# A change to a kernel

A Trainium2 kernel in raw Bass for eight cores. Each change is traced through the code before it is run; then its result is given, and at the end why.

## The inputs

From the reference program:

~~~python
D_MODEL = 1024
BATCH = 8
SEQ = 4096
DEPTH = 1
DA_HEADS = 4
DA_V_DIM = D_MODEL // (2 * DA_HEADS)
DA_HEAD_DIM = DA_V_DIM // 2
A_QK = DA_HEADS * 2 * DA_HEAD_DIM
A_V = DA_HEADS * DA_V_DIM
Q_BLOCK = 128
GLA_HEADS = 4
GLA_DV = D_MODEL // (2 * GLA_HEADS)
GLA_DK = GLA_DV // 2
B_QK = GLA_HEADS * GLA_DK
B_V = GLA_HEADS * GLA_DV
GLA_GATE_RANK = 16
GLA_TAU = 16.0
GLA_CHUNK = 64
RMS_EPS = 1e-6
SPLITS = (A_QK, A_QK, A_V, A_V,
          B_QK, B_QK, B_V, B_V, GLA_GATE_RANK,
          D_MODEL, D_MODEL)
D_IN = sum(SPLITS)
kernel_name = 'hybrid_diffattn_gla_gated_merge'
def setup_inputs(seed: int = 0) -> dict:
    key = jax.random.key(seed)
    ks = jax.random.split(key, 16)
    L = DEPTH
    nrm = jax.random.normal
    f32 = jnp.float32
    return {
        'x': nrm(ks[0], (BATCH, SEQ, D_MODEL), f32),
        'g_pre': 1.0 + 0.05 * nrm(ks[1], (L, D_MODEL), f32),
        'w_in': nrm(ks[2], (L, D_MODEL, D_IN), f32) * D_MODEL ** -0.5,
        'lam_q1': 0.1 * nrm(ks[3], (L, DA_HEAD_DIM), f32),
        'lam_k1': 0.1 * nrm(ks[4], (L, DA_HEAD_DIM), f32),
        'lam_q2': 0.1 * nrm(ks[5], (L, DA_HEAD_DIM), f32),
        'lam_k2': 0.1 * nrm(ks[6], (L, DA_HEAD_DIM), f32),
        'g_sub_a': 1.0 + 0.05 * nrm(ks[7], (L, DA_V_DIM), f32),
        'w_alpha': nrm(ks[8], (L, GLA_GATE_RANK, B_QK), f32) * GLA_GATE_RANK ** -0.5,
        'b_alpha': 0.1 * nrm(ks[9], (L, B_QK), f32),
        'g_sub_b': 1.0 + 0.05 * nrm(ks[10], (L, GLA_DV), f32),
        'w_up_a': nrm(ks[11], (L, A_V, D_MODEL), f32) * A_V ** -0.5,
        'w_up_b': nrm(ks[12], (L, B_V, D_MODEL), f32) * B_V ** -0.5,
        'w_out': nrm(ks[13], (L, D_MODEL, D_MODEL), f32) * D_MODEL ** -0.5,
        'g_post': 1.0 + 0.05 * nrm(ks[14], (L, D_MODEL), f32),
    }
~~~

## The kernel

This version passes the check below. Parts that the changes do not touch are left out, as marked.

~~~python
import math
from contextlib import ExitStack
import numpy as np
import ml_dtypes
import concourse.bass as bass
import concourse.mybir as mybir
from concourse.bass_utils import run_bass_kernel_spmd
F32 = mybir.dt.float32
BF16 = mybir.dt.bfloat16
AF = mybir.ActivationFunctionType
ALU = mybir.AluOpType
AX = mybir.AxisListType
S = 4096
D = 1024
T = 512
NT = S // T
DIN = 5648
EPS = 1e-6
LAM_INIT = 0.8 - 0.6 * math.exp(-0.3 * 0)
SLOPES = [2.0 ** (-8.0 * (h + 1) / 4) for h in range(4)]
C_QA, C_KA, C_VA, C_ZA, C_QB, C_VB, C_ZB, C_LR, C_GA, C_GB = 0, 512, 1024, 1536, 2048, 2560, 3072, 3584, 3600, 4624
W_QA, W_KA, W_VA, W_ZA, W_QK, W_VB, W_ZB, W_G, W_U, W_O = 0, 1, 2, 3, 4, 5, 6, 7, 11, 13
PLAIN_COL = {W_QA: C_QA, W_KA: C_KA, W_VA: C_VA, W_ZA: C_ZA, W_QK: C_QB, W_VB: C_VB, W_ZB: C_ZB}
NCHUNK = 15
EXP_SHIFT = 20.0
NORM_LIMIT = 134.0
TURN_X = lambda t: t >= 2
TURN_K = lambda t: t >= 1
TURN_B = lambda t: t >= 1
TURN_A = lambda t: 1 <= t < NT - 1
REACH = [int((104.0 + 2 * 137.0 / 8 + 127 * s) / (128 * s)) for s in SLOPES]
ENGS = ("pe", "act", "dve", "pool", "sp")
SEM_LAT = 0.15
class _Buf:
    __slots__ = ("pool", "seq", "i", "users", "left", "before")
    def __init__(self, pool, seq):
        self.pool = pool
        self.seq = seq
        self.i = None
        self.users = []
        self.left = 0
        self.before = ()
class _Op:
    __slots__ = ("eng", "alts", "fn", "deps", "bufs", "is_dma", "sem", "val", "needs_inc", "prio", "idx", "mode", "atom", "table",
                 "stream", "pre", "nleft", "succ", "start", "fin", "ready", "nbytes")
class _Prog:
    def __init__(self):
        self.ops = []
        self.last_writer = {}
        self.readers = {}
        self.stream = None
        self.work = {}
        self.early_key = None
        self.pools, self.fifo, self.made, self.given, self.base, self.limit = {}, {}, {}, {}, {}, {}
    def pool(self, name, n, fifo=True, early=0):
        self.pools[name] = [None] * (n + early)
        self.base[name] = n
        self.limit[name] = None
        self.fifo[name] = fifo
        self.made[name] = 0
        self.given[name] = 0
    def close(self, name):
        self.limit[name] = self.made[name]
    def at(self, *stream):
        self.stream = stream
    def buf(self, pool):
        self.made[pool] += 1
        return _Buf(pool, self.made[pool] - 1)
    def op(self, alts, fn, reads=(), writes=(), dma=None, nbytes=0, mode=None, atom=None, claim=(), after=(), table=None):
        o = _Op()
        o.alts, o.fn, o.eng = alts, fn, None
        o.is_dma, o.nbytes = dma is not None, nbytes
        o.sem, o.val, o.needs_inc = dma, 0, o.is_dma
        o.idx, o.mode, o.atom, o.table = len(self.ops), mode, atom, table
        o.stream = self.stream
        o.prio = self.work.get(o.stream, 0.0)
        if "pe" in alts:
            self.work[o.stream] = o.prio + alts["pe"][0]
        o.succ, o.start, o.fin, o.ready = [], 0.0, 0.0, 0.0
        deps = {}
        for k in reads:
            w = self.last_writer.get(k)
            if w is not None:
                deps[w.idx] = (w, 0)
        for k in writes:
            for r in self.readers.get(k, ()):
                deps.setdefault(r.idx, (r, 1))
            w = self.last_writer.get(k)
            if w is not None and deps.get(w.idx, (w, 9))[1] != 0:
                deps[w.idx] = (w, 2)
        deps.pop(o.idx, None)
        o.deps = list(deps.values())
        pre = {}
        for k in after:
            for r in self.readers.get(k, ()):
                pre[r.idx] = r
            w = self.last_writer.get(k)
            if w is not None:
                pre[w.idx] = w
        o.pre = [r for i, r in pre.items() if i not in deps]
        o.bufs = []
        if self.early_key is not None and any(
                isinstance(b, _Buf) and b.pool in ("w", "xa", "hb") for b in [k[0] if isinstance(k, tuple) else k for k in list(reads) + list(writes)]):
            self.readers.setdefault("vxdone", []).append(o)
            self.readers.setdefault("xrdone", []).append(o)
            self.readers.setdefault("ytdone", []).append(o)
        for k in list(reads) + list(writes) + list(claim):
            b = k[0] if isinstance(k, tuple) else k
            if isinstance(b, _Buf) and b not in o.bufs:
                o.bufs.append(b)
                b.users.append(o)
                b.left += 1
        for k in reads:
            self.readers.setdefault(k, []).append(o)
        for k in writes:
            self.last_writer[k] = o
            self.readers[k] = []
        self.ops.append(o)
        return o
    def schedule(self):
        ops = self.ops
        free = dict.fromkeys(ENGS, 0.0)
        avail = {e: [] for e in ENGS}
        pools = self.pools
        dma_free = 0.0
# ... lines 126 to 128 left out
        atoms = {}
        for o in ops:
            b, e = o.stream[:2]
            o.prio = b + (e - b) * o.prio / max(self.work.get(o.stream, 0.0), 0.01)
            o.nleft = len(o.deps) + len(o.pre)
            for d, _ in o.deps:
                d.succ.append(o)
            for d in o.pre:
                d.succ.append(o)
            if o.atom is not None:
                atoms[o.atom] = atoms.get(o.atom, 0) + 1
        for o in ops:
            if o.nleft == 0:
                for e in o.alts:
                    avail[e].append(o)
        order = []
        def place(pool):
            best, bt = None, 0.0
            late = self.limit[pool] is not None and self.given[pool] >= self.limit[pool]
            for i, b in enumerate(pools[pool][:self.base[pool]] if late else pools[pool]):
                if b is None:
                    return i, 0.0
                if b.left == 0:
                    t = max(u.fin for u in b.users) + SEM_LAT
                    if best is None or t < bt:
                        best, bt = i, t
            return best, bt
        while len(order) < len(ops):
            best = None
            placed = {}
            for e in ENGS:
                ef = free[e]
                for o in avail[e]:
                    if e == "pe" and lock is not None and o.atom != lock:
                        continue
                    st = o.ready if o.ready > ef else ef
                    if best is not None and st > best[0]:
                        continue
                    if len(o.alts) > 1 and any(max(o.ready, free[a]) + o.alts[a][0] < st + o.alts[e][0] for a in o.alts):
                        continue
                    ok = True
                    for b in o.bufs:
                        if b.i is None:
                            if self.fifo[b.pool] and b.seq != self.given[b.pool]:
                                ok = False
                                break
                            if b.pool not in placed:
                                placed[b.pool] = place(b.pool)
                            i, t = placed[b.pool]
                            if i is None:
                                ok = False
                                break
                            st = max(st, t)
                        else:
                            for u in b.before:
                                if u.fin + SEM_LAT > st:
                                    st = u.fin + SEM_LAT
                    if not ok:
                        continue
                    key = (st, o.prio, o.idx)
                    if best is None or key < best[:3]:
                        best = (st, o.prio, o.idx, o, e)
            if best is None: self.report(avail)
            assert best is not None, ("stuck", len(order), [(e, [x.idx for x in avail[e]][:5]) for e in ENGS])
            st, _, _, o, e = best
            for b in o.bufs:
                if b.i is None:
                    i, _t = place(b.pool)
                    old = pools[b.pool][i]
                    b.before = list(old.users) if old is not None else ()
                    b.i = i
                    pools[b.pool][i] = b
                    self.given[b.pool] += 1
                if b.before:
                    o.deps.extend((u, 1) for u in b.before)
                b.left -= 1
            for a in o.alts:
                avail[a].remove(o)
            occ, tail = o.alts[e]
            if e == "pe" and o.mode != pe_mode:
                st += 0.1
                pe_mode = o.mode
            if e == "act" and o.table is not None and o.table != table:
                st += 1.29
                table = o.table
            o.eng, o.start = e, st
            free[e] = st + occ
            if o.is_dma:
                dma_free = max(dma_free, free[e]) + o.nbytes / 300e3
                o.fin = dma_free + 1.8
            else:
                o.fin = free[e] + tail
            if e == "pe" and o.atom is not None:
                if lock is None:
                    lock, lock_left = o.atom, atoms[o.atom]
                lock_left -= 1
                if lock_left == 0:
                    lock = None
            order.append(o)
            for s in o.succ:
                s.nleft -= 1
                if s.nleft == 0:
                    r = 0.0
                    for d, _ in s.deps:
                        if d.eng == "pe" and "pe" in s.alts:
                            t = d.start
                        elif "pe" in s.alts:
                            t = d.fin + 0.11
                        else:
                            t = d.fin + SEM_LAT
                        r = max(r, t)
                    s.ready = r
                    for a in s.alts:
                        avail[a].append(s)
        self.ops = order
        self.span = max(o.fin for o in order)
    def report(self, avail):
        for nm, bs in self.pools.items():
            print(nm, [(b.seq, b.left, b.users[0].idx) if b else None for b in bs], "given", self.given[nm])
        for e in ENGS:
            for x in avail[e][:5]:
                print(e, x.idx, [(b.pool, b.seq, b.i) for b in x.bufs])
    def bodies(self, sem_of):
        ops = self.ops
        def waits(o, d, kind):
            if d.is_dma or d.eng != o.eng:
                return True
            return o.eng in ("act", "dve", "pool")
        for o in ops:
            for d, kind in o.deps:
                if not d.is_dma and waits(o, d, kind):
                    d.needs_inc = True
        cnt = dict.fromkeys(ENGS, 0)
        dcnt = {}
        for o in ops:
            if o.is_dma:
                name = o.sem()
                dcnt[name] = dcnt.get(name, 0) + 16
                o.sem, o.val = sem_of(name), dcnt[name]
            elif o.needs_inc:
                cnt[o.eng] += 1
                o.sem, o.val = sem_of(o.eng), cnt[o.eng]
        known = {e: {} for e in ENGS}
        at_issue = {}
        waits_of = {}
        for n, o in enumerate(ops):
            kn = known[o.eng]
            need = []
            for d in sorted((d for d, kind in o.deps if waits(o, d, kind)), key=lambda d: -at_issue[d.idx][0]):
                if kn.get(id(d.sem), 0) >= d.val:
                    continue
                need.append((d.sem, d.val))
                for k, v in at_issue[d.idx][1].items():
                    if kn.get(k, 0) < v:
                        kn[k] = v
                kn[id(d.sem)] = max(kn.get(id(d.sem), 0), d.val)
            waits_of[o.idx] = need
            at_issue[o.idx] = (n, dict(kn) if o.needs_inc else None)
        def make(eng_name):
            my_ops = [o for o in ops if o.eng == eng_name]
            def body(e):
                for o in my_ops:
                    need = {}
                    for sem, v in waits_of[o.idx]:
                        need[id(sem)] = (sem, max(v, need.get(id(sem), (None, 0))[1]))
                    for sem, v in need.values():
                        e.wait_ge(sem, v)
                    ins = o.fn(e)
                    if o.needs_inc and ins is not None:
                        ins.then_inc(o.sem, 16 if o.is_dma else 1)
            return body
        return {eng_name: make(eng_name) for eng_name in ENGS}
def _pe(n):
    return {"pe": (max(n / 2400.0 + 0.0025, 0.025), 0.17)}
def _dve(n, rate=1.0, scalars=0):
    return (0.068 + 0.06 * scalars + n / rate / 960.0, 0.095)
def _act(n, psum=False):
    return ((0.051 if psum else 0.093) + n / 1200.0, 0.115)
def _pool(n):
    return (0.25 + n / 350.0, 0.05)
def _build(ntiles=NT):
    nc = bass.Bass("TRN2", target_bir_lowering=False, dynamic_dma_scratch_size=1024)
    def din(name, shape, dt=F32):
        return nc.dram_tensor(name, shape, dt, kind="ExternalInput").ap()
# ... lines 313 to 324 left out
    out = nc.dram_tensor("out", [S, D], F32, kind="ExternalOutput").ap()
    wsc = nc.dram_tensor("wsc", [NCHUNK, 128, 4096], BF16).ap()
    with ExitStack() as es:
        def SB(name, shape, dt):
            return es.enter_context(nc.sbuf_tensor("sb_" + name, shape, dt))
        def PSM(name, shape, dt):
            return es.enter_context(nc.psum_tensor("ps_" + name, shape, dt))
        KT = SB("KT", [128, 4, S], BF16)
        V = SB("V", [128, 4 * NT, 4, 130], BF16)
        NW = 3
        NWX = 2
        vx = V[:, 2 * NT:4 * NT, :, :].rearrange("p g h c -> p (g h c)")
        wbuf = [SB(f"wbuf{i}", [128, 4096], BF16) for i in range(NW)] + [vx[:, i * 4096:(i + 1) * 4096] for i in range(NWX)]
        wlr = SB("wlr", [128, 8, 32], BF16)
        walpha = SB("walpha", [128, 256], BF16)
        xr = [SB(f"xr{i}", [128, 1024], F32) for i in range(2)]
        xa = [SB(f"xa{i}", [128, 1024], F32) for i in range(2)] + xr
        hT = [SB(f"hT{i}", [128, 8, T], BF16) for i in range(2)]
        QT = [SB(f"QT{i}", [128, 4, T], BF16) for i in range(2)]
# ... lines 344 to 350 left out
        NTMP = 5
# ... lines 352 to 365 left out
        NPT = 4
        PT = [SB(f"PT{i}", [128, 2, T], BF16) for i in range(NPT)]
        NO = 4
# ... lines 369 to 383 left out
        NST = 4
        statA, statF, statB, statE = ([SB(f"stat{c}{i}", [128, 12], F32) for i in range(NST)] for c in "AFBE")
        lamv = tmp[0][:, 0:256]
        lamt = tmp[0][:, 256:384]
        wlr_st = tmp[1][:, 0:128].rearrange("p (kc c) -> p kc c", kc=8)
        walpha_st = tmp[1][:, 128:384]
        NSTG = 8
        stg = [KT[:, i // 2, 2048 + (i % 2) * 1024:2048 + (i % 2 + 1) * 1024].bitcast(F32) for i in range(NSTG)]
        sqk = SB("sqk", [128, 2, T], BF16)
        block2 = SB("block2", [128, 2, 32], BF16)
        ones = SB("ones", [128, 128], BF16)
        norm = SB("norm", [128, NT + 2], F32)
        okay = SB("okay", [128, 1], BF16)
        flag = SB("flag", [128, 1], mybir.dt.int32)
        qk = PSM("qk", [128, 4, 512], F32)
        acc = [PSM(f"acc{i}", [128, 512], F32) for i in range(2)]
        NPG = 2
        pg = [PSM(f"pg{i}", [128, 512], F32) for i in range(NPG)]
        def program(tag, near):
            P = _Prog()
            for nm, n in (("pg", NPG), ("w", NW), ("xa", 2), ("xr", 2), ("hb", 2), ("tmp", NTMP), ("PT", NPT), ("oaf", NO), ("otmp", 2),
                          ("statA", NST), ("statF", NST), ("statB", NST), ("statE", NST), ("stg", NSTG), ("gatedB", 2)):
                P.pool(nm, n, nm not in ("pg", "tmp"), {"w": NWX, "xa": 2, "hb": 4}.get(nm, 0))
            sems = {}
            def sem_of(name):
                if name not in sems:
                    sems[name] = es.enter_context(nc.semaphore(f"s{tag}_{name}"))
                return sems[name]
            for nm in ENGS:
                sem_of(nm)
            for nm in (["cst0", "cst1", "cst2"] + [f"stg{i}" for i in range(NSTG)] + [f"wld{i}" for i in range(NW + NWX)] + [f"wst{i}" for i in range(NW + NWX)]
                       + [f"xa{i}" for i in range(4)] + [f"xr{i}" for i in range(2)] + [f"sxr{i}" for i in range(2)] + [f"sxa{i}" for i in range(2)] + ["ko0", "ko1"]
                       + [f"th{i}" for i in range(6)] + ["tk0", "tk1", "tb0", "tb1"] + [f"ta{i}" for i in range(4)]):
                sem_of(nm)
            def ptr(b):
                return pg[b.i][:, :].bitcast(BF16).rearrange("p (n c) -> p n c", c=128)
            def load(fn_out, src, sem, writes, nbytes, reads=()):
                return P.op({"sp": (0.38, 0.0)}, lambda e: e.dma_start(out=fn_out(), in_=src), reads=reads, writes=writes, dma=sem,
                            nbytes=nbytes)
            def copy(out_f, in_f, reads, writes, n, psum=True, bf_in=False, engs=("dve", "act")):
                alts = {}
                if "dve" in engs:
                    alts["dve"] = _dve(n, (2.0 if bf_in else 1.0) if psum else 2.0)
                if "act" in engs:
                    alts["act"] = _act(n, psum)
                if "pool" in engs:
                    alts["pool"] = _pool(n)
                def fn(e):
                    if e is nc.scalar:
                        return e.activation(out=out_f(), in_=in_f(), func=AF.Copy)
                    return e.tensor_copy(out=out_f(), in_=in_f())
                return P.op(alts, fn, reads=reads, writes=writes)
            def turn(out_f, in_f, reads, writes, sem, nbytes):
                return P.op({"sp": (0.6, 0.0)}, lambda e: e.dma_start_transpose(out=out_f(), in_=in_f()), reads=reads, writes=writes, dma=sem,
                            nbytes=2 * nbytes)
            def mm(out_f, lhsT, rhs, start, stop, n, reads, writes, mode="full", atom=None, claim=(), after=(), **kw):
                lf = lhsT if callable(lhsT) else (lambda: lhsT)
                rf = rhs if callable(rhs) else (lambda: rhs)
                return P.op(_pe(n), lambda e: e.matmul(out=out_f(), lhsT=lf(), rhs=rf(), start=start, stop=stop, **kw),
                            reads=reads, writes=writes, mode=mode, atom=atom, claim=claim, after=after)
            def transpose(out_f, in_f, reads, writes, after=()):
                return P.op(_pe(128), lambda e: e.transpose(out=out_f(), in_=in_f(), identity=ident[:]), reads=list(reads) + ["ident"],
                            writes=writes, mode="full", after=after)
            consts = ((ident[:], ident_d, "ident", 0), (smalls[:], smalls_d, "smalls", 0),
                      (eft[:], ef_d, "eft", 1), (lamv, lamv_d, "lamv", 1), (tri4[:], tri_d, "tri4", 1),
                      (rmask[:], rmask_d, "rmask", 1), *((walpha_st[32 * j:32 * j + 16, :], w_alpha, f"wast{j}", 1) for j in range(4)),
                      (wlr_st, w_in[:, C_LR:C_LR + 16].rearrange("(kc p) c -> p kc c", p=128), "wlrst", 1), (gpost[:], gpost_d, "gpost", 2))
            for n in range(3):
                P.at((-3, -0.95, -0.3)[n], 0)
                keys = []
                for dst, src, key, m in consts:
                    if m == n:
                        load(lambda dst=dst: dst, src, lambda n=n: f"cst{n}", [key], 60000)
                        keys.append(key)
                for k in keys:
                    P.last_writer[k] = P.ops[-1]
            P.at(-0.95, 0)
            setup = {"lamv": P.buf("tmp"), "w": P.buf("tmp")}
            b_lam, b_w = setup["lamv"], setup["w"]
            b_lam.i, b_w.i = 0, 1
            P.pools["tmp"][0], P.pools["tmp"][1] = b_lam, b_w
            def small(eng, n, fn, reads, writes):
                return P.op({eng: _pool(n) if eng == "pool" else (_act(n) if eng == "act" else _dve(n))}, fn, reads=reads, writes=writes)
            small("pool", 4, lambda e: e.memset(mhalf[:], -0.5), [], ["mhalf"])
            small("pool", 256, lambda e: e.memset(state[:], 0.0), [], ["state"])
            small("pool", 128, lambda e: e.memset(stbf[:], 0.0), [], ["stbf"])
            small("pool", 1024, lambda e: e.memset(qtT[:], 0.0), [], ["qtT0", "qtT1"])
            small("pool", 128, lambda e: e.memset(walpha[:], 0.0), [], ["wazero"])
            small("pool", 128, lambda e: e.memset(wlr[:], 0.0), [], ["wlzero"])
            if near:
                small("pool", 64, lambda e: e.memset(block2[:], 0.0), [], ["block2z"])
                for v in range(2):
# ... lines 476 to 479 left out
            def v_ef(half):
                for par in range(2):
                    vv = V[:, half * 2 * NT:(half + 1) * 2 * NT, :, 128].rearrange("p (g two) h -> p g two h", two=2)[:, :, par, :]
                    small("dve", 64, lambda e, vv=vv, par=par: e.tensor_copy(out=vv, in_=eft[:, par * 4:par * 4 + 4].unsqueeze(1).to_broadcast([128, NT, 4])),
                          ["eft"], [f"Vef{half}{par}"] + (["vxdone"] if half else []))
# ... lines 485 to 489 left out
            small("dve", 128, lambda e: e.reduce_sum(out=lams[:, 0:2], in_=lamt.rearrange("p (a b) -> p a b", a=2), axis=AX.X),
                  ["lamt0", "lamt1", b_lam], ["lams01"])
            small("act", 2, lambda e: e.activation(out=lams[:, 2:4], in_=lams[:, 0:2], func=AF.Exp), ["lams01"], ["lams23"])
            small("dve", 1, lambda e: e.tensor_tensor(out=lams[:, 4:5], in0=lams[:, 3:4], in1=lams[:, 2:3], op=ALU.subtract), ["lams23"], ["nlam0"])
            small("dve", 1, lambda e: e.tensor_scalar(out=lams[:, 5:6], in0=lams[:, 4:5], scalar1=-LAM_INIT, scalar2=None, op0=ALU.add),
# ... lines 495 to 504 left out
            small("dve", 128, lambda e: e.tensor_tensor(out=wlr[:, :, 0:16], in0=wlr_st, in1=smalls[:, 0:8].unsqueeze(2).to_broadcast([128, 8, 16]),
                                                        op=ALU.mult), ["wlrst", "smalls", "wlzero", b_w], ["wlr"])
            def fill(t):
                P.at(t, t + 1, "fill")
            converted = set()
            WB = [-0.2] * 3 + [0.5] * 4 + [1.5] * 8
            def piece(w, k, c, src, rearr, scale, skey):
                b = P.buf("stg")
                P.op({"sp": (0.38, 0.0)}, lambda e: e.dma_start(out=stg[b.i] if rearr is None else stg[b.i].rearrange("p (a c) -> p a c", a=rearr), in_=src),
                     writes=[b], dma=lambda: f"stg{b.i}", nbytes=262144, claim=[w])
                def fn(e):
                    dst = wbuf[w.i][:, k * 512:(k + 1) * 512]
                    if e is nc.scalar:
                        return e.activation(out=dst, in_=stg[b.i], func=AF.Copy, scale=scale)
                    return e.tensor_scalar(out=dst, in0=stg[b.i], scalar1=scale, scalar2=None, op0=ALU.mult)
                P.op({"dve": _dve(512, 2.0, 1), "act": (0.6, 0.115), "pool": (1.2, 0.05)}, fn, reads=[b, "stgdone"] + skey, writes=[(w, k)])
            def acquire(c):
                w = P.buf("w")
                if c in converted:
                    P.op({"sp": (0.38, 0.0)}, lambda e: e.dma_start(out=wbuf[w.i][:, :], in_=wsc[c]), reads=[f"wsc{c}"],
                         writes=[(w, k) for k in range(8)], dma=lambda: f"wld{w.i}", nbytes=1 << 20)
                    return w
                converted.add(c)
                for k in range(8):
                    if c in PLAIN_COL:
                        src = w_in[k * 128:(k + 1) * 128, PLAIN_COL[c]:PLAIN_COL[c] + 512]
                        piece(w, k, c, src, None, (scq if c == W_QA else smalls)[:, k:k + 1], ["scq" if c == W_QA else "smalls"])
                    elif c < W_U:
                        j = c - W_G
                        src = w_in[k * 128:(k + 1) * 128, C_GA:C_GA + 2048].rearrange("p (two c) -> p two c", two=2)[:, :, j * 256:(j + 1) * 256]
                        piece(w, k, c, src, 2, smalls[:, k:k + 1], ["smalls"])
                    elif c < W_O:
                        ab, kc, j = k // 4, k % 4, c - W_U
                        src = w_up[ab][kc * 128:(kc + 1) * 128, j * 512:(j + 1) * 512]
                        piece(w, k, c, src, None, scu[:, ab:ab + 1], [f"scu{ab}"])
                    else:
                        kc, hh = (c - W_O) * 4 + k // 2, k % 2
                        src = w_out[kc * 128:(kc + 1) * 128, hh * 512:(hh + 1) * 512]
                        piece(w, k, c, src, None, 0.5, [])
                keep, P.stream = P.stream, (WB[c], WB[c] + 1)
                P.op({"sp": (0.38, 0.0)}, lambda e: e.dma_start(out=wsc[c], in_=wbuf[w.i][:, :]), reads=[(w, k) for k in range(8)],
                     writes=[f"wsc{c}"], dma=lambda: f"wst{w.i}", nbytes=1 << 20)
                P.stream = keep
                return w
            def group(b, n, reads, lhs, rhs, count=512, claim=(), after=(), out_f=None, last=(), mode="full"):
                for kc in range(n):
                    mm(out_f or (lambda: pg[b.i][:, :]), lambda kc=kc: lhs(kc), lambda kc=kc: rhs(kc), kc == 0, kc == n - 1, count,
                       reads if kc in (0, n - 1) else [], [b] + (list(last) if kc == n - 1 else []), mode=mode, claim=claim if kc == 0 else (),
                       after=after if kc == 0 else ())
            def wk(w):
                return [(w, k) for k in range(8)]
            def fm(w, t, col, b, claim=(), after=(), last=()):
                group(b, 8, wk(w) + [f"hT{t % 2}_{s}" for s in range(4)], lambda kc: wbuf[w.i][:, kc * 512 + col:kc * 512 + col + 128],
                      lambda kc: hT[t % 2][:, kc, :], claim=claim, after=after, last=last)
            def tm(w, t, s, b, claim=(), after=()):
                group(b, 8, wk(w) + [f"hT{t % 2}_{s}"], lambda kc: hT[t % 2][:, kc, s * 128:(s + 1) * 128],
                      lambda kc: wbuf[w.i][:, kc * 512:(kc + 1) * 512], claim=claim, after=after)
            def stage_a(t):
                P.at(t - 0.6, t - 0.15, "a") if t > 1 else P.at((-2, -0.5)[t], (-1, -0.3)[t], "a")
                for s in range(4):
                    g = 4 * t + s
                    xb, h, st = P.buf("xa"), P.buf("hb"), P.buf("statA")
                    load(lambda xb=xb: xa[xb.i][:], x[g * 128:(g + 1) * 128, :], lambda xb=xb: f"xa{xb.i}", [xb], 524288,
                         reads=[f"gates{t - 2}"] if t >= 2 else [])
                    P.op({"act": (1.04, 0.02)}, lambda e, xb=xb, h=h, st=st: e.activation(out=hb[h.i][:, :], in_=xa[xb.i][:], func=AF.Square,
                                                                                               accum_out=statA[st.i][:, 0:1]),
                         reads=[xb], writes=[h, st])
                    P.op({"dve": _dve(1)}, lambda e, st=st: e.tensor_scalar(out=statA[st.i][:, 1:2], in0=statA[st.i][:, 0:1], scalar1=1.0 / D, scalar2=EPS,
                                                                           op0=ALU.mult, op1=ALU.add), reads=[st], writes=[(st, 1)])
                    P.op({"pool": (0.45, 0.1)}, lambda e, st=st: e.tensor_tensor(out=statA[st.i][:, 2:3], in0=statA[st.i][:, 1:2], in1=mhalf[:, 0:1], op=ALU.pow),
                         reads=[(st, 1), "mhalf"], writes=[(st, 2)])
                    P.op({"dve": _dve(1024, 2.0, 1)}, lambda e, xb=xb, h=h, st=st: e.tensor_scalar(out=hb[h.i][:, :], in0=xa[xb.i][:], scalar1=statA[st.i][:, 2:3],
                                                                                           scalar2=None, op0=ALU.mult),
                         reads=[xb, (st, 2)], writes=[h])
                    if TURN_X(t):
                        turn(lambda s=s: hT[t % 2][:, :, s * 128:(s + 1) * 128], lambda h=h: hb[h.i][:, :], [h], [f"hT{t % 2}_{s}"],
                             lambda h=h: f"th{h.i}", 262144)
                        continue
                    b = P.buf("pg")
                    for kc in range(8):
                        transpose(lambda kc=kc, b=b: ptr(b)[:, kc, :], lambda kc=kc, h=h: hb[h.i][:, kc * 128:(kc + 1) * 128], [h], [b],
                                  after=[f"hT{t % 2}_{s}"])
                    copy(lambda t=t, s=s: hT[t % 2][:, :, s * 128:(s + 1) * 128], lambda b=b: ptr(b), [b], [f"hT{t % 2}_{s}"], 1024, bf_in=True)
            def silu(w, t, s, dst, key):
                b, z = P.buf("pg"), P.buf("tmp")
                tm(w, t, s, b, claim=[z], after=[f"{key}{s}"])
                P.op({"act": _act(512, True)}, lambda e: e.activation(out=tmp[z.i][:], in_=pg[b.i][:], func=AF.Tanh, scale=0.5), table="tanh", reads=[b], writes=[z])
                P.op({"dve": _dve(512)}, lambda e: e.scalar_tensor_tensor(out=dst[:, s, :], in0=tmp[z.i][:], scalar=1.0, in1=pg[b.i][:], op0=ALU.add,
                                                                         op1=ALU.mult), reads=[b, z], writes=[f"{key}{s}"])
            def b_qa(w, t):
                for j in range(4):
                    b = P.buf("pg")
                    fm(w, t, j * 128, b, after=[f"QT{t % 2}_{j}"])
                    copy(lambda j=j: QT[t % 2][:, j, :], lambda b=b: pg[b.i][:], [b], [f"QT{t % 2}_{j}"], 512)
            def b_ka(w, t):
                for j in range(4):
                    b = P.buf("pg")
                    fm(w, t, j * 128, b)
                    copy(lambda j=j: KT[:, j, t * T:(t + 1) * T], lambda b=b: pg[b.i][:], [b], [f"KT{j}_{t}"] + (["stgdone"] if t == 4 else []), 512)
            def b_va(w, t):
                if t == 4:
                    v_ef(1)
                for s in range(4):
                    b = P.buf("pg")
                    tm(w, t, s, b)
                    g = 4 * t + s
                    P.op({"dve": _dve(512)}, lambda e, g=g, b=b: e.tensor_tensor(
                        out=V[:, g, :, 0:128], in0=pg[b.i][:].rearrange("p (h c) -> p h c", h=4),
                        in1=eft[:, (g % 2) * 4:(g % 2) * 4 + 4].unsqueeze(2).to_broadcast([128, 4, 128]), op=ALU.mult),
                        reads=[b, "eft", f"Vef{g // (2 * NT)}{g % 2}"], writes=[f"V{g}"])
# ... lines 615 to 645 left out
            def stage_batt(t, ws):
                for i, (c, f) in enumerate(((W_QA, b_qa), (W_KA, b_ka), (W_VA, b_va))):
                    if i == len(ws):
                        ws.append(acquire(c))
                    f(ws[i], t)
                if near:
                    keep = P.stream
                    norms(t)
                    if t == ntiles - 1:
                        decide(t)
                    P.stream = keep
            def stage_za(t):
                w = acquire(W_ZA)
                for s in range(4):
                    silu(w, t, s, szA, "szA")
# ... lines 661 to 723 left out
            def gb_home(t):
                if t == ntiles - 1 and ntiles > 1:
                    return QT[(t + 1) % 2], "gbL", [f"QT{(t + 1) % 2}_{h}" for h in range(4)]
                return gbT, "gbT", []
# ... lines 728 to 783 left out
            def stage_att(t):
                P.at(t, t + 1, "att")
                units = [(h, u) for u in range(2) for h in range(4)]
                def live(h, u, i, kbi, a):
                    d = 2 * (2 * t + u - i) + a - kbi
                    return d >= 0 and (not near or d <= REACH[h])
                def pieces(h, u, i):
                    got, off = [], 0
                    for kbi in sorted(range(2), key=lambda k: (-sum(live(h, u, i, k, a) for a in range(2)), k)):
                        av = [a for a in range(2) if live(h, u, i, kbi, a)]
                        if av:
                            got.append((kbi, av, off))
                            off += 128 * len(av)
                    return got, off
# ... lines 798 to 800 left out
                def qk_pair(p, half, atom, other=None):
                    h, u, i = p
                    U = 2 * t + u
# ... lines 804 to 824 left out
                        def tri(e):
                            v = PT[pt.i][:].rearrange("p m (b c) -> p m b c", c=128)[:, :, 0:4:2, :]
                            return e.affine_select(out=v, in_=v, pattern=[[0, 2], [0, 2], [1, 128]], compare_op=ALU.is_ge, fill=0.0, base=0,
                                                   channel_multiplier=-1)
                        P.op({"pool": (0.7, 0.05)}, tri, reads=[pt], writes=[pt])
                def pv_pair(p):
                    h, u, i = p
                    U = 2 * t + u
# ... lines 833 to 876 left out
            def tanh_home(t, j, ab):
                if t < ntiles - 1 or ntiles == 1 or j > 3:
                    z = P.buf("tmp")
                    return lambda: tmp[z.i][:], [z], [z]
                if j < 2:
                    if ab == 0:
                        ends[j] = P.buf("xa")
                    z = ends[j]
                    return lambda: xa[z.i][:, ab * 512:(ab + 1) * 512], [(z, ab)], [z]
                q = 2 * (j - 2) + ab
                v = hT[(t + 1) % 2][:, 2 * q:2 * q + 2, :].rearrange("p a b -> p (a b)").bitcast(F32)
                return lambda: v, [f"hX{q}"] + [f"hT{(t + 1) % 2}_{i}" for i in range(4)], []
            ends = {}
            tanhs = {}
            def gates(t, j, wg):
                for ab in range(2):
                    b = P.buf("pg")
                    ap, keys, claim = tanh_home(t, j, ab)
                    col = ab * 256 + (j % 2) * 128
                    fm(wg, t, col, b, claim=claim, last=[f"gates{t}"] if j == 7 and ab == 1 else [])
                    P.op({"act": _act(512, True)}, lambda e, b=b, ap=ap: e.activation(out=ap(), in_=pg[b.i][:], func=AF.Tanh, scale=0.5), table="tanh",
                         reads=[b], writes=keys)
                    tanhs[t, j, ab] = ap, keys[:1]
# ... lines 900 to 944 left out
            def stage_f(t):
# ... lines 946 to 954 left out
                for s in range(4):
# ... lines 956 to 958 left out
                    xt = lambda xb=xb, kind=kind: (xa if kind == "xa" else xr)[xb.i]
                    load(lambda xt=xt: xt()[:], x[g * 128:(g + 1) * 128, :], lambda xb=xb, kind=kind: f"{kind}{xb.i}", [xb] + (["xrdone"] if g == 0 else []),
                         524288, reads=[] if last else ["yT0"])
                    zs = []
                    for hh in range(2):
                        b, z = P.buf("pg"), P.buf("tmp")
                        zs.append(z)
                        group(b, 8, [f"yT{kc}" for kc in range(8)] + [wo[i][1][2 * k + hh] for i in range(2) for k in range(4)],
                              lambda kc, s=s: yT[:, kc, s * 128:(s + 1) * 128],
                              lambda kc, hh=hh: (wo[kc // 4][0]() if callable(wo[kc // 4][0]) else wo[kc // 4][0])[
                                  :, (kc % 4) * 1024 + hh * 512:(kc % 4) * 1024 + (hh + 1) * 512], claim=[z])
                        P.op({"act": (0.571, 0.02)}, lambda e, b=b, st=st, hh=hh: e.activation(out=junk[:, hh, :], in_=pg[b.i][:], func=AF.Square,
                                                                                                     accum_out=statF[st.i][:, hh:hh + 1]),
                             reads=[b], writes=[(st, hh), f"junk{hh}"])
# ... lines 973 to 984 left out
                    P.op({"sp": (0.38, 0.0)}, lambda e, xt=xt, g=g: e.dma_start(out=out[g * 128:(g + 1) * 128, :], in_=xt()[:]),
                         reads=[xb, (xb, 0), (xb, 1)], writes=[f"out{g}"], dma=lambda xb=xb, kind=kind: f"s{kind}{xb.i}", nbytes=524288)
            P.early_key = True
            stage_a(0)
            if ntiles > 1:
                stage_a(1)
            P.close("xa")
            P.close("hb")
            ws = []
# ... lines 994 to 1016 left out
                if t < ntiles:
                    stage_za(t)
                if t > 0:
                    stage_e(t - 1, 4 if t == ntiles == NT else 0)
                    stage_f(t - 1)
                if t < ntiles:
                    stage_glaproj(t)
                    stage_gla(t)
                    stage_att(t)
                if 1 <= t and t + 1 < ntiles:
                    stage_a(t + 1)
                    fill(t)
                    stage_batt(t + 1, [])
            P.op({"sp": (0.05, 0.0)}, lambda e: None, reads=[f"out{g}" for g in range(4 * ntiles)] + [f"wsc{c}" for c in range(NCHUNK)], writes=["end"])
            P.schedule()
            return P, P.bodies(sem_of)
        first, quick = program("n", True)
        rest, full = program("f", False)
        _build.span, _build.full_span = first.span, rest.span
        gate = es.enter_context(nc.semaphore("s_gate"))
        block = es.enter_context(nc.Block())
        def run(name):
            def body(e):
                quick[name](e)
                far = e.value_load(flag[0:1, 0:1])
                with e.If(far != 0):
                    e.drain()
                    e.sem_inc(gate, 1)
                    e.wait_ge(gate, len(ENGS))
                    full[name](e)
            return body
        for name, deco in (("pe", block.tensor), ("act", block.scalar), ("dve", block.vector), ("pool", block.gpsimd), ("sp", block.sync)):
            deco(run(name))
        _build.sbuf_left = nc.sbuf_bytes_remaining
    return nc
def _host_consts():
# ... lines 1053 to 1062 left out
    return {
        "ident": np.eye(128, dtype=np.float32).astype(bf),
        "tri4": np.tile(tri, (1, 4)).astype(bf),
# ... lines 1066 to 1068 left out
_CACHE = {}
def kernel(x, g_pre, w_in, lam_q1, lam_k1, lam_q2, lam_k2, g_sub_a, w_alpha, b_alpha, g_sub_b, w_up_a, w_up_b, w_out, g_post):
    f = np.float32
    x = np.asarray(x, f)
    if "nc" not in _CACHE:
        _CACHE["nc"] = _build()
    nc = _CACHE["nc"]
# ... lines 1076 to 1096 left out
~~~

## The check

Each version is built for the chip and then run in the instruction-level simulator with its race detector on. The run must end, and the outputs must be finite and agree with the reference within bounds. A version can fail by a data race, a semaphore race, a deadlock, NaN or inf, wrong values, a read of memory that it has not written, or a refusal by the build. The simulator fills memory that was never written with NaN and refuses most reads of bytes that still belong to an earlier tile. The race detector takes semaphore waits and drains, with what follows from them, as order. Queue order serves between TensorE's matmuls and transposes, except in the row-tile case below; on another engine it does not order a compute instruction's write after an earlier compute instruction's read, whatever the distance. It also counts as data races, when nothing orders them, two engines on one PSUM bank and 32-partition quadrant, reads included; two matmuls from different row tiles of one tiling mode into one bank and quadrant; and two Pool instructions in which different Q7 cores both read or both write the same 16 partitions, the cores being counted from each operand's start partition. A wait on an engine's compute instruction covers its earlier compute instructions. Most reads of SBUF or PSUM bytes last written under another tensor's name are refused, padding included.

## Change 1, to the kernel above

~~~diff
--- before.py
+++ after.py
@@ -24,6 +24,7 @@
 NCHUNK = 15
 EXP_SHIFT = 20.0
 NORM_LIMIT = 134.0
+ROUNDS = 4
 TURN_X = lambda t: t >= 2
 TURN_K = lambda t: t >= 1
 TURN_B = lambda t: t >= 1
@@ -31,6 +32,7 @@
 REACH = [int((104.0 + 2 * 137.0 / 8 + 127 * s) / (128 * s)) for s in SLOPES]
 ENGS = ("pe", "act", "dve", "pool", "sp")
 SEM_LAT = 0.15
+DMA_US = {1 << 20: 2.8, 1 << 19: 1.55, 1 << 18: 0.9}
 class _Buf:
     __slots__ = ("pool", "seq", "i", "users", "left", "before")
     def __init__(self, pool, seq):
@@ -42,9 +44,10 @@
         self.before = ()
 class _Op:
     __slots__ = ("eng", "alts", "fn", "deps", "bufs", "is_dma", "sem", "val", "needs_inc", "prio", "idx", "mode", "atom", "table",
-                 "stream", "pre", "nleft", "succ", "start", "fin", "ready", "nbytes")
+                 "stream", "pre", "nleft", "succ", "start", "fin", "ready", "nbytes", "due", "heirs")
 class _Prog:
-    def __init__(self):
+    def __init__(self, due=None):
+        self.due = due
         self.ops = []
         self.last_writer = {}
         self.readers = {}
@@ -76,7 +79,8 @@
         o.prio = self.work.get(o.stream, 0.0)
         if "pe" in alts:
             self.work[o.stream] = o.prio + alts["pe"][0]
-        o.succ, o.start, o.fin, o.ready = [], 0.0, 0.0, 0.0
+        o.succ, o.start, o.fin, o.ready, o.heirs = [], 0.0, 0.0, 0.0, []
+        o.due = None if self.due is None else self.due[o.idx]
         deps = {}
         for k in reads:
             w = self.last_writer.get(k)
@@ -185,9 +189,9 @@
                                     st = u.fin + SEM_LAT
                     if not ok:
                         continue
-                    key = (st, o.prio, o.idx)
+                    key = (st, o.prio if e == "pe" or o.due is None else o.due, o.idx)
                     if best is None or key < best[:3]:
-                        best = (st, o.prio, o.idx, o, e)
+                        best = (*key, o, e)
             if best is None: self.report(avail)
             assert best is not None, ("stuck", len(order), [(e, [x.idx for x in avail[e]][:5]) for e in ENGS])
             st, _, _, o, e = best
@@ -201,6 +205,8 @@
                     self.given[b.pool] += 1
                 if b.before:
                     o.deps.extend((u, 1) for u in b.before)
+                    for u in b.before:
+                        u.heirs.append(o)
                 b.left -= 1
             for a in o.alts:
                 avail[a].remove(o)
@@ -214,7 +220,7 @@
             o.eng, o.start = e, st
             free[e] = st + occ
             if o.is_dma:
-                dma_free = max(dma_free, free[e]) + o.nbytes / 300e3
+                dma_free = max(dma_free, free[e]) + DMA_US.get(o.nbytes, o.nbytes / 290e3)
                 o.fin = dma_free + 1.8
             else:
                 o.fin = free[e] + tail
@@ -242,6 +248,17 @@
                         avail[a].append(s)
         self.ops = order
         self.span = max(o.fin for o in order)
+    def needs(self):
+        due = {}
+        end = self.span
+        for o in reversed(self.ops):
+            d = end
+            for s in o.succ + o.heirs:
+                lag = 0.11 if "pe" in s.alts else SEM_LAT
+                d = min(d, (s.start if s.eng == "pe" else due[s.idx]) - lag)
+            occ, tail = o.alts[o.eng]
+            due[o.idx] = d - (o.fin - o.start)
+        return due
     def report(self, avail):
         for nm, bs in self.pools.items():
             print(nm, [(b.seq, b.left, b.users[0].idx) if b else None for b in bs], "given", self.given[nm])
@@ -399,8 +416,8 @@
         acc = [PSM(f"acc{i}", [128, 512], F32) for i in range(2)]
         NPG = 2
         pg = [PSM(f"pg{i}", [128, 512], F32) for i in range(NPG)]
-        def program(tag, near):
-            P = _Prog()
+        def program(tag, near, due=None, dry=False):
+            P = _Prog(due)
             for nm, n in (("pg", NPG), ("w", NW), ("xa", 2), ("xr", 2), ("hb", 2), ("tmp", NTMP), ("PT", NPT), ("oaf", NO), ("otmp", 2),
                           ("statA", NST), ("statF", NST), ("statB", NST), ("statE", NST), ("stg", NSTG), ("gatedB", 2)):
                 P.pool(nm, n, nm not in ("pg", "tmp"), {"w": NWX, "xa": 2, "hb": 4}.get(nm, 0))
@@ -409,12 +426,13 @@
                 if name not in sems:
                     sems[name] = es.enter_context(nc.semaphore(f"s{tag}_{name}"))
                 return sems[name]
-            for nm in ENGS:
-                sem_of(nm)
-            for nm in (["cst0", "cst1", "cst2"] + [f"stg{i}" for i in range(NSTG)] + [f"wld{i}" for i in range(NW + NWX)] + [f"wst{i}" for i in range(NW + NWX)]
-                       + [f"xa{i}" for i in range(4)] + [f"xr{i}" for i in range(2)] + [f"sxr{i}" for i in range(2)] + [f"sxa{i}" for i in range(2)] + ["ko0", "ko1"]
-                       + [f"th{i}" for i in range(6)] + ["tk0", "tk1", "tb0", "tb1"] + [f"ta{i}" for i in range(4)]):
-                sem_of(nm)
+            if not dry:
+                for nm in ENGS:
+                    sem_of(nm)
+                for nm in ([f"cst{i}" for i in range(12)] + [f"stg{i}" for i in range(NSTG)] + [f"wld{i}" for i in range(NW + NWX)] + [f"wst{i}" for i in range(NW + NWX)]
+                           + [f"xa{i}" for i in range(4)] + [f"xr{i}" for i in range(2)] + [f"sxr{i}" for i in range(2)] + [f"sxa{i}" for i in range(2)] + ["ko0", "ko1"]
+                           + [f"th{i}" for i in range(6)] + ["tk0", "tk1", "tb0", "tb1"] + [f"ta{i}" for i in range(4)]):
+                    sem_of(nm)
             def ptr(b):
                 return pg[b.i][:, :].bitcast(BF16).rearrange("p (n c) -> p n c", c=128)
             def load(fn_out, src, sem, writes, nbytes, reads=()):
@@ -435,7 +453,7 @@
                 return P.op(alts, fn, reads=reads, writes=writes)
             def turn(out_f, in_f, reads, writes, sem, nbytes):
                 return P.op({"sp": (0.6, 0.0)}, lambda e: e.dma_start_transpose(out=out_f(), in_=in_f()), reads=reads, writes=writes, dma=sem,
-                            nbytes=2 * nbytes)
+                            nbytes=2 * nbytes - 1)
             def mm(out_f, lhsT, rhs, start, stop, n, reads, writes, mode="full", atom=None, claim=(), after=(), **kw):
                 lf = lhsT if callable(lhsT) else (lambda: lhsT)
                 rf = rhs if callable(rhs) else (lambda: rhs)
@@ -450,13 +468,9 @@
                       (wlr_st, w_in[:, C_LR:C_LR + 16].rearrange("(kc p) c -> p kc c", p=128), "wlrst", 1), (gpost[:], gpost_d, "gpost", 2))
             for n in range(3):
                 P.at((-3, -0.95, -0.3)[n], 0)
-                keys = []
-                for dst, src, key, m in consts:
+                for i, (dst, src, key, m) in enumerate(consts):
                     if m == n:
-                        load(lambda dst=dst: dst, src, lambda n=n: f"cst{n}", [key], 60000)
-                        keys.append(key)
-                for k in keys:
-                    P.last_writer[k] = P.ops[-1]
+                        load(lambda dst=dst: dst, src, lambda i=i: f"cst{i}", [key], 60000)
             P.at(-0.95, 0)
             setup = {"lamv": P.buf("tmp"), "w": P.buf("tmp")}
             b_lam, b_w = setup["lamv"], setup["w"]
@@ -517,7 +531,7 @@
                     if e is nc.scalar:
                         return e.activation(out=dst, in_=stg[b.i], func=AF.Copy, scale=scale)
                     return e.tensor_scalar(out=dst, in0=stg[b.i], scalar1=scale, scalar2=None, op0=ALU.mult)
-                P.op({"dve": _dve(512, 2.0, 1), "act": (0.6, 0.115), "pool": (1.2, 0.05)}, fn, reads=[b, "stgdone"] + skey, writes=[(w, k)])
+                P.op({"dve": _dve(512, 2.0, 1), "act": (0.6, 0.115), "pool": (1.7, 0.05)}, fn, reads=[b, "stgdone"] + skey, writes=[(w, k)])
             def acquire(c):
                 w = P.buf("w")
                 if c in converted:
@@ -1029,8 +1043,14 @@
                     stage_batt(t + 1, [])
             P.op({"sp": (0.05, 0.0)}, lambda e: None, reads=[f"out{g}" for g in range(4 * ntiles)] + [f"wsc{c}" for c in range(NCHUNK)], writes=["end"])
             P.schedule()
-            return P, P.bodies(sem_of)
-        first, quick = program("n", True)
+            return P, None if dry else P.bodies(sem_of)
+        due, shortest = None, None
+        for _ in range(ROUNDS):
+            trial, _none = program("n", True, due, True)
+            if shortest is None or trial.span < shortest[0]:
+                shortest = trial.span, due
+            due = trial.needs()
+        first, quick = program("n", True, shortest[1])
         rest, full = program("f", False)
         _build.span, _build.full_span = first.span, rest.span
         gate = es.enter_context(nc.semaphore("s_gate"))
~~~

### Trace

1. Hunks, in order.
 - `ROUNDS = 4` and the table `DMA_US` are new module constants.
 - `_Op` gains slots `due` and `heirs`, and `_Prog` takes `due`.
 - `op` sets `o.heirs = []` and `o.due`.
 - `schedule` uses `o.due` as the second sort key off PE, records heirs of a slot, and models DMA time by table.
 - `needs()` computes a latest start per op.
 - `program` gains `due` and `dry`; semaphores are made only if not dry, and `cst0..2` becomes `cst0..11`.
 - `turn` passes `2 * nbytes - 1`.
 - Constant loads get one semaphore each, and the rewrite of `P.last_writer` goes.
 - The Pool cost of `piece` goes from 1.2 to 1.7.
 - Four dry programs precede the real near program.
 No tensor, PSUM bank or instruction operand is altered.

2. Is `o.due` read before the index exists? `o.idx` is set at `o.idx, o.mode, o.atom, o.table = len(self.ops), ...`, several lines above `self.due[o.idx]`. Both new names are in `__slots__`. Round 0 passes `due=None`, so the value is None and the old key is used. Rounds 1 to 3 use the dict from `trial.needs()`, which walks every op of `self.ops`. In the printed code, creation of ops depends only on `near`, `ntiles` and `t`. `converted`, `ends`, `tanhs` and `setup` are made anew inside each `program`. So op 0, a middle op and the "end" op carry the same index each round, and no lookup misses.

3. Does `needs` meet a successor with no entry? It goes in reverse schedule order. A member of `o.succ` is released only when `nleft` reaches 0, hence is placed after `o`. An heir is appended when it uses a slot whose earlier users have `left == 0`, hence is also later. One odd case: within the loop `b.left -= 1` runs before the next buffer's `place`, so an op holding an old and a new buffer of one pool could become its own heir. No printed op holds an old and a new buffer of one pool; they join new slots of different pools, such as `[b]` of "pg" with claim `[z]` of "tmp", or `stg` with `w`. The left-out ops are not judged. `s.start if s.eng == "pe" else due[s.idx]` is therefore defined.

4. Tuple shape: `best = (*key, o, e)` has five members. `best[:3]` compares against `key`, and `st, _, _, o, e = best` unpacks five. Closed.

5. Does the new order break a dependency? Waits come from `o.deps`, formed at `op` from read and write keys and extended by `b.before` at placement. `bodies` walks the final order. `waits` returns True for any DMA producer, any other engine, and also same-engine pairs on act, dve and pool. Only PE to PE, where queue order serves, goes without. Each engine body is that same global list filtered by engine, so every wait names an op earlier in one total order. A circular wait at run time cannot arise from reordering.
 The skip `kn.get(id(d.sem), 0) >= d.val` rests on knowledge that the producer held at issue, all of it obtained by waits on its own queue before it. This holds whatever the order.

6. Can the greedy placement now get stuck? "pg" and "tmp" are not fifo; the others give slots in creation order by `b.seq != self.given[b.pool]`. Printed "tmp" slots are claimed by the first matmul of a group (`claim=[z]`), and PE still sorts by `o.prio`. With 2 "pg" slots, a group allocates at its first matmul. Its consumers need no further slot in printed cases such as silu's tanh and multiply and the QT and KT copies. Ops in stage_gla, ups and stage_att are left out, so a jam there cannot be excluded, though nothing printed shows one. The assertion would surface it in a dry round or, for the far program, when that program is scheduled.

7. DMA semaphores under a new order. Take `xa{xb.i}`: a second load into slot 0 waits through `b.before` for the Square and the tensor_scalar that waited for the first load, so two loads never count together. `th{h.i}`: the next hb write in that slot waits for the turn, whose key `[h]` makes it a user. `wst{w.i}`: the store is a user of `w`, so the next load into that slot waits for it. `stg{b.i}` is guarded by its conversion likewise. Values are summed in final order, which is SP's issue order. The uses of `tk`, `tb`, `ta` and `ko` are left out.

8. Borrowed memory. `wbuf[3..4]` lie in the upper half of V. While `early_key` is set, every op touching "w", "xa" or "hb" becomes a reader of "vxdone", and `v_ef(1)` writes it; the V writes need `Vef1{par}`. So order is by key, not timing. `xa[2..3] = xr`: only g == 0 writes "xrdone". Is the load of g = 1 into xr1 then loose? The pool "xr" is fifo, so g = 0 goes first on SP. The waits stand on SP's own queue ahead of g = 1. Closed. Staging in KT columns 2048 and up is closed for t = 4 by "stgdone". For t = 5 the copies have no such key, but the x load reads `gates3` and the KT groups stand behind projections and earlier stages, far past chunk 14's conversions. The detector would need a path, and the PE stream supplies one after stage_f(0) has waited for W_O. stage_f is partly left out.

9. Constants. Entries: ident, smalls, eft, lamv, tri4, rmask make 6; walpha's four make 10; wlr_st 11; gpost 12. So `i` runs 0 to 11 and `[f"cst{i}" for i in range(12)]` matches. Lambda binding is `lambda i=i`. Each wait is now for 16 on a private semaphore. The skill page "DMA: Bandwidth & Descriptors" says that only the full 16 means all data has landed, and advises a semaphore per transfer in flight; this follows it.
 What goes with the removed block is the wait for the whole group. Does a reader name only one key of its group? Printed readers: transposes name "ident"; the wlr multiply names "wlrst", "smalls", "wlzero"; b_va and v_ef name "eft"; piece names "smalls", "scq" or "scu". The walpha conversion and the readers of tri4 and rmask are left out; a missing key there would be newly exposed. The key list `f"wast{j}"` suggests one per quadrant, but does not prove it.
10. Semaphore count per real program: 5 engines + 12 + 8 + 5 + 5 + 4 + 2 + 2 + 2 + 2 + 6 + 4 + 4 = 61. Two programs and `gate` give 123, against 105 before. The core has 256, of which some are reserved. Dry programs make none, because `P.bodies` is skipped and `sem_of` is guarded, so no name such as `sn_pe` is made twice.

11. Costs. `2 * 262144 - 1 = 524287` misses the table and gives 1.8 us; plain 524288 gives 1.55. These shape the schedule only: order, slots and, where an op has a choice, the engine. `(1.7, 0.05)` shifts conversions between dve, act and pool, and the same `fn` runs, SBUF to SBUF on each. The far program is reordered too, through `DMA_US`.

12. PSUM reads by two engines on one bank: in silu, DVE's read depends on ACT's write of `z`. In stage_f the Square reads `b` on ACT, and its partner reader is left out. If that pair were ordered only by luck, a new schedule could show it. No printed line does.

13. Weighing: no certain fault was found. The riskiest change is removing the group-wide constant wait, closed for printed readers by their own keys, such as `["wlrst", "smalls", "wlzero", b_w]`. Next is the free reordering, closed by waits derived from `o.deps`. What remains is chiefly an unprinted missing key or bank pair, which could show as a data race or as a read of unwritten memory. The forecast is that the version passes.

Verdict before the run: it passes the check (chance of passing: 82 in 100).

### Result

The version passed the check.

## Why change 1 passed

A near version read memory that it had not written, or went out of bounds:

~~~text
RuntimeError: Attempt to read data for sbuf tensor sb_ident (id: 60) accessed memory that's uninitialized
~~~

From that version to this one:

~~~diff
--- before.py
+++ after.py
@@ -430,5 +430,5 @@
                 for nm in ENGS:
                     sem_of(nm)
-                for nm in (["cst0", "cst1", "cst2"] + [f"stg{i}" for i in range(NSTG)] + [f"wld{i}" for i in range(NW + NWX)] + [f"wst{i}" for i in range(NW + NWX)]
+                for nm in ([f"cst{i}" for i in range(12)] + [f"stg{i}" for i in range(NSTG)] + [f"wld{i}" for i in range(NW + NWX)] + [f"wst{i}" for i in range(NW + NWX)]
                            + [f"xa{i}" for i in range(4)] + [f"xr{i}" for i in range(2)] + [f"sxr{i}" for i in range(2)] + [f"sxa{i}" for i in range(2)] + ["ko0", "ko1"]
                            + [f"th{i}" for i in range(6)] + ["tk0", "tk1", "tb0", "tb1"] + [f"ta{i}" for i in range(4)]):
@@ -469,11 +469,7 @@
             for n in range(3):
                 P.at((-3, -0.95, -0.3)[n], 0)
-                keys = []
-                for dst, src, key, m in consts:
+                for i, (dst, src, key, m) in enumerate(consts):
                     if m == n:
-                        load(lambda dst=dst: dst, src, lambda n=n: f"cst{n}", [key], 60000)
-                        keys.append(key)
-                for k in keys:
-                    P.last_writer[k] = P.ops[-1]
+                        load(lambda dst=dst: dst, src, lambda i=i: f"cst{i}", [key], 60000)
             P.at(-0.95, 0)
             setup = {"lamv": P.buf("tmp"), "w": P.buf("tmp")}
~~~

The danger lies between `o.due` and the constant loads. The near version kept one semaphore per group, and after each group ran `P.last_writer[k] = P.ops[-1]`. Readers of "ident" thus depended on the load of "smalls", the last one created. That held in the passing kernel: both loads had equal `prio`, so `idx` put ident first on SP, and the wait for smalls asked `cst0` for 32, the total of both.

`needs()` breaks this. The ident load has no successor once its key points elsewhere, so its due time counts back from `end = self.span`, while smalls is wanted early. Smalls goes first and receives value 16, because `bodies` numbers increments in scheduled order. The transposes wait for 16, and nothing waits for ident. This matches the message, which names `sb_ident` as uninitialized.

Here `load(lambda dst=dst: dst, src, lambda i=i: f"cst{i}", [key], 60000)` leaves each load as the writer of its own key, with its own semaphore. Its readers are its successors, so its due time is real, and their wait is for its own 16. The rule comes from the code: in `bodies`, a dependency on one DMA covers another that SP did not know complete at its issue only through shared semaphore counts in issue order. The DMA page's advice of one semaphore per transfer in flight agrees.

On a chip. No chip run of this version is shown, and a pass in the simulator leaves that open.

The trace in hindsight. The forecast was right. Step 9 decided it, with its 12 loads on 12 semaphores and a wait for each printed reader. It did not see why the old block had to go. Step 13 is false in "The riskiest change is removing the group-wide constant wait": under due order that wait covers only smalls at value 16, and keeping it was the fault. Step 5 checked that waits follow `o.deps` but did not ask whether an aliased `last_writer` leaves `o.deps` incomplete. The counts 61, 123 and 105 hold on recount. Steps 3, 6, 7, 8, 9 and 12 left doubts on unprinted lines, and step 8's path for t = 5 was a guess; the pass settles them only for what was built and executed in the check.

To carry over. When a scheduler's sort key changes, look for dependencies recorded on one operation to stand for several, and check that the stand-in is still issued last and that every real producer keeps its own successors.
